# A change to a kernel

A Trainium2 kernel in raw Bass. Each change is traced through the code before it is run; then its result is given, and at the end why.

## The inputs

From the reference program:

~~~python
D_MODEL = 1024
BATCH = 1
SEQ = 256
DEPTH = 2
HEAD_DIM = 64
SWA_HEADS = 6
SWA_KV_HEADS = 2
SWA_WINDOW = 128
SWA_BLOCK = 128
SSD_HEADS = 6
SSD_HEAD_DIM = 64
SSD_D_INNER = SSD_HEADS * SSD_HEAD_DIM
SSD_GROUPS = 2
SSD_STATE = 64
SSD_CONV = 5
SSD_CHUNK = 128
DIFF_HEADS = 4
DIFF_QK_DIM = 32
DIFF_V_DIM = 2 * DIFF_QK_DIM
DIFF_Q_BLOCK = 128
N_ALIBI_HEADS = SWA_HEADS + DIFF_HEADS
A_Q_DIM = SWA_HEADS * HEAD_DIM
A_KV_DIM = SWA_KV_HEADS * HEAD_DIM
SSD_BC_DIM = SSD_GROUPS * SSD_STATE
SSD_CONV_DIM = SSD_D_INNER + 2 * SSD_BC_DIM
SSD_DT_DIM = 2 * SSD_HEADS
DIFF_QK_WIDTH = DIFF_HEADS * 2 * DIFF_QK_DIM
DIFF_V_WIDTH = DIFF_HEADS * DIFF_V_DIM
D_IN = A_Q_DIM + 2 * A_KV_DIM + SSD_D_INNER + SSD_CONV_DIM + SSD_DT_DIM + 2 * DIFF_QK_WIDTH + DIFF_V_WIDTH
D_MIX = A_Q_DIM + SSD_D_INNER + DIFF_V_WIDTH
N_EXPERT_GROUPS = 4
EXPERTS_PER_GROUP = 8
N_EXPERTS = N_EXPERT_GROUPS * EXPERTS_PER_GROUP
EXPERT_TOP_K = 2
D_FF_EXPERT = 512
NORM_EPS = 1e-6
~~~

The reference program's inputs, by name, type and shape:

~~~text
x: float32 [1, 256, 1024]
attn_norm_w: float32 [2, 1024]
w_in: float32 [2, 1024, 2444]
swa_sink: float32 [2, 6]
ssd_conv_w: float32 [2, 5, 640]
ssd_conv_b: float32 [2, 640]
ssd_dt_bias: float32 [2, 2, 6]
ssd_a_log: float32 [2, 2, 6]
ssd_d: float32 [2, 6]
ssd_norm_w: float32 [2, 384]
diff_lambda: float32 [2, 4, 32]
diff_subln_w: float32 [2, 64]
w_out: float32 [2, 1024, 1024]
ffn_norm_w: float32 [2, 1024]
w_router_group: float32 [2, 1024, 4]
b_router_group: float32 [2, 4]
w_router_expert: float32 [2, 1024, 32]
b_router_expert: float32 [2, 32]
w_gate: float32 [2, 32, 1024, 512]
w_up: float32 [2, 32, 1024, 512]
w_down: float32 [2, 32, 512, 1024]
final_norm_w: float32 [1024]
~~~

## The kernel

This version passes the check below. Parts that the changes do not touch are left out, as marked.

~~~python
import math
from contextlib import ExitStack
import concourse.bass as bass
from concourse import mybir
ALU = mybir.AluOpType
ACT = mybir.ActivationFunctionType
AX_X = mybir.AxisListType.X
F32 = mybir.dt.float32
BF16 = mybir.dt.bfloat16
I32 = mybir.dt.int32
P = 128
DEPTH, SEQ, D = 2, 256, 1024
TT = SEQ // P
KC = D // P
EPS = 1e-6
NEG = -1e30
A_H, A_KV, A_D = 6, 2, 64
REP = A_H // A_KV
WINDOW = 128
S_H, S_P, S_N, S_G, TAPS = 6, 64, 64, 2, 5
S_IN = S_H * S_P
S_REP = S_H // S_G
C_H, C_QK, C_V = 4, 32, 64
A_Q, A_K = A_H * A_D, A_KV * A_D
S_CONV = S_IN + 2 * S_G * S_N
CC = S_CONV // P
O_AQ = 0
O_AK = O_AQ + A_Q
O_AV = O_AK + A_K
O_Z = O_AV + A_K
O_XBC = O_Z + S_IN
O_DT = O_XBC + S_CONV
O_CQ = O_DT + 2 * S_H
O_CK = O_CQ + 2 * C_H * C_QK
O_CV = O_CK + 2 * C_H * C_QK
D_IN = O_CV + C_H * C_V
D_MIX = A_Q + S_IN + C_H * C_V
MC = D_MIX // P
SLOPE = [2.0 ** (-8.0 * (i + 1) / (A_H + C_H)) for i in range(A_H + C_H)]
A_SCALE, C_SCALE = A_D ** -0.5, C_QK ** -0.5
W_IN_PIECES = [(O_XBC, 512), (O_XBC + 512, O_CK - O_XBC - 512), (O_AQ, O_AV), (O_AV, O_XBC - O_AV), (O_CK, D_IN - O_CK)]
W_OUT_PIECES = [(0, 512), (512, 512)]
OUT_ROWS = MC // 2
PIECES = len(W_IN_PIECES) + len(W_OUT_PIECES)
PW = 512
NG, EPG = 4, 8
NE = NG * EPG
FF = 512
FC = FF // P
SLOTS = 32
NQ = P // SLOTS
GQ, DQ = FF // NQ, D // NQ
MORE = SEQ // SLOTS - 1
HALF = KC // 2
CHUNK = KC * PW
RING, LATE, REACH = 8, 2, 7
WEIGHTS = ([("in", n) for n in range(len(W_IN_PIECES))] + [("out", n) for n in range(len(W_OUT_PIECES))]
           + [(part, e) for e in range(NE) for part in ("gate", "up", "down")])
PLACE = {c: n for n, c in enumerate(WEIGHTS)}
ALL = [(li, part, n) for li in range(DEPTH) for part, n in WEIGHTS]
K_AN, K_FN, K_CW, K_CB = 0, KC, 2 * KC, 2 * KC + CC * TAPS
NCOL = K_CB + CC
ROWS = 32 + 2 * S_H
R_SN = 0
R_SL = R_SN + S_IN
R_D = R_SL + C_V
R_DTB = R_D + S_H
R_AL = R_DTB + 2 * S_H
R_SK = R_AL + 2 * S_H
R_LP = R_SK + A_H
R_LI = R_LP + 4 * C_QK
R_RB = R_LI + 2
NROW = R_RB + NG + NE
ORDER = """
    sq xT.0 xT.1 xT.2 xT.3 rs par conv.0 xbc.0 xbc.1 silu.0 conv.1 ak conv.2 xbc.2 xbc.3 silu.1 silu.2 conv.3
    xbc.4 aq.0 silu.3 xs.0 conv.4 dt aS.0 silu.4 dta aq.1 xs.1 cum cumT sc.0 aq.2 nm.0 cb.0 cb.1 sc.1 rows.0 pT.0
    seg.0.0 seg.0.1 sc.2 nm.1 xdt row.0.0 row.0.1 aS.1 vz.0 sc.3 seg.1.0 y.0 seg.1.1 row.1.0 row.1.1 seg.2.0 lam
    zs.0 seg.2.1 row.2.0 aS.2 nm.2 cq.0 pT.1 rows.1 y.1 row.2.1 sc.4 vz.1 seg.3.0 nm.3 seg.3.1 y.2 row.3.0
    row.3.1 rows.2 seg.4.0 seg.4.1 row.4.0 row.4.1 ck.0 nm.4 seg.5.0 zs.1 y.3 seg.5.1 cq.1 row.5.0 y.4 row.5.1
    ck.1 pT.2 pT.3 sc.5 cS.0 sc.6 y.5 sc.7 oa.0 pT.4 cv nm.5 oa.1 ybn pT.5 nm.6 yT.0 yT.1 oa.2 pT.6 sc.8 cS.1
    sc.9 sc.10 nm.7 outA.0 sc.11 pT.7 sc.12 nm.8 od.0 outA.1 pT.8 sc.13 outA.2 od.1 pT.9 od.2 od.3 nm.9 outA.3
    ycn cT outB.0 outB.1 outB.2 outB.3 xc2.0 xc2.1 xc2.2 xc2.3 fT.0 fT.1 fT.2 fT.3 sq2 rs2 lg seed route rank hot
    ov xn2
"""
STEPS = [(name, *map(int, index)) for name, *index in (step.split(".") for step in ORDER.split())]
ON_PE = {"xT", "rs", "xbc", "dt", "cq", "aq", "ak", "cum", "xs", "cb", "cumT", "rows", "aS", "cS", "y", "vz", "pT", "ck", "cv", "oa", "od",
         "yT", "cT", "outA", "outB", "fT", "lg", "seed", "rank", "ov"}
ON_DVE = {"xc2", "hot", "sq", "xT", "par", "lam", "dt", "dta", "conv", "silu", "cum", "xdt", "seg", "row", "sc", "nm", "y", "zs", "ybn", "ycn", "sq2", "rs2",
          "lg", "route", "rank", "ov"}
ON_ACT = {"sq", "rs", "par", "lam", "dta", "cumT", "silu", "row", "sc", "vz", "zs", "pT", "ck", "cv", "oa", "od", "yT", "cT", "cq",
          "aq", "ak", "xs", "cb", "sq2", "xn2", "route"}
def shared(step):
    return step[0] in ("xbc", "fT")
def on(engine, step):
    if engine == "pe":
        return step[0] in ON_PE
    if shared(step):
        return (step[1] % 2 == 0) == (engine == "act")
    return step[0] in (ON_DVE if engine == "dve" else ON_ACT)
COUNT = {e: {} for e in ("pe", "act", "dve")}
# ... lines 101 to 104 left out
def piece_of(step):
    kind = step[0]
    if kind in ("outA", "outB"):
        return len(W_IN_PIECES) + (kind == "outB")
    return {"xbc": int(step[-1] == 4), "dt": 1, "cq": 1, "aq": 2, "ak": 2, "vz": 3, "ck": 4, "cv": 4}.get(kind)
USERS = [[step for step in COUNT["pe"] if piece_of(step) == n] for n in range(PIECES)]
FREED_BY = [steps[-1] for steps in USERS]
HT_USERS = [step for step in COUNT["pe"] if piece_of(step) in range(len(W_IN_PIECES))]
LATE_FREED_BY = [("y", S_H - 1), ("outB", NQ - 1)]
def freed_when(li, part, n):
    if part in ("in", "out"):
        return (li, 0, PE_PLACE[FREED_BY[n if part == "in" else len(W_IN_PIECES) + n]])
    return (li, 1 + n, 1 if part == "down" else 0)
# ... lines 118 to 120 left out
    for li, part, n in ALL:
# ... lines 122 to 134 left out
PE_PLACE = {step: i for i, step in enumerate(COUNT["pe"])}
SLOT_OF, HELD_BY = place_chunks()
USES = {c: 1 + sum(SLOT_OF[b] == SLOT_OF[c] for b in ALL[:i]) for i, c in enumerate(ALL)}
def reader(step):
    if shared(step):
        return "act" if step[1] % 2 == 0 else "dve"
    return "dve" if step[0] in ("xT", "dt", "cum", "sc", "y", "lg", "rank", "ov") else "act"
PE_STEPS = list(COUNT["pe"])
FIRST_OUT = PE_STEPS.index(("outA", 0))
AT = {step: i for i, step in enumerate(STEPS)}
HEAD = [i % A_KV * REP + i // A_KV for i in range(A_H)]
def tenants(step):
    if step[0] == "aS":
        return [("sc", A_KV * step[1] + i) for i in range(A_KV)]
    if step[0] == "cS":
        return [("sc", A_H + 4 * step[1] + i) for i in range(4)]
    if step[0] == "rows":
        return [("row", 2 * step[1] + 1, d) for d in range(2)]
    return [step]
def read_at(tenant):
    at = AT[tenant]
    if tenant[0] == "pT" and tenant[1] >= 2:
        h = tenant[1]
        at = max(at, AT["oa", min(h // 2 - 1, 2)] if h < A_H + 2 else AT["od", h - A_H - 2])
    return at
BANK, HELD = {}, {}
# ... lines 161 to 175 left out
def build_encoder(nc, x_in, cols, rows, w_in, w_out, w_router, w_gate, w_up, w_down, final_w, out):
    with ExitStack() as ctx:
        def sem(name):
            return ctx.enter_context(nc.semaphore(name))
        base = [-(-nc.sbuf_base // 64) * 64]
        def sb(name, shape, dt=F32, at=None):
            size = math.prod(shape[1:]) * (2 if dt == BF16 else 4)
            here = at[0] if at is not None else base[0]
            t = nc.alloc_sbuf_tensor_at(name, shape, dt, offset=here)
            (at if at is not None else base)[0] = here + -(-size // 64) * 64
            return t
        x = sb("x", [P, TT, D])
        wr = sb("wr", [P, KC, NG + NE])
        colp = sb("colp", [P, NCOL])
        fnk = sb("fnk", [P, KC])
        rowp = sb("rowp", [P, NROW])
        ident = sb("ident", [P, P])
        upto = sb("upto", [P, P])
        since = sb("since", [P, P])
        before = sb("before", [P, P])
# ... lines 196 to 207 left out
        xn = sb("xn", [P, TT, D], at=q)
# ... lines 209 to 212 left out
        xdt = sb("xdt", [P, 2, TT, S_IN], at=q)
        CBs = [sb("CBs0", [P, TT, SEQ], at=q)]
        q = [late[0] + 4 * (TT * D + TT * S_IN)]
        E = [sb(f"E{i}", [P, 3, P], at=q) for i in range(2)]
# ... lines 217 to 219 left out
        hT = sb("hT", [P, KC, SEQ], at=q)
        mixT = hT
        aqT = sb("aqT", [P, REP, SEQ], at=q)
        akT = sb("akT", [P, SEQ], at=q)
        cqT = sb("cqT", [P, 2, SEQ], at=q)
        ckT = sb("ckT", [P, 2, SEQ], at=q)
        assert q[0] <= arena
        m = [arena]
        PAD = SEQ + TAPS - 1
        xpad = sb("xpad", [P, CC, PAD], at=m)
# ... lines 230 to 232 left out
        cumT = yc
        vz = sb("vz", [P, TT, PW], at=m)
        cv = sb("cv", [P, TT, C_H * C_V], at=m)
        pbuf = [sb(f"pbuf{i}", [P, TT, SEQ], at=m) for i in range(3)]
        ptb = [sb(f"ptb{i}", [P, TT, SEQ], at=m) for i in range(2)]
        tmp = sb("tmp", [P, S_IN], at=m)
        st = sb("st", [P, 32], at=m)
        dts = sb("dts", [P, TT, 2 * S_H], at=m)
        dta = sb("dta", [P, TT, ROWS], at=m)
        sp = sb("sp", [P, 4, TT * 2 * S_H], at=m)
        cum = sb("cum", [P, TT, 3, 2 * S_H], at=m)
# ... lines 244 to 248 left out
        lam = sb("lam", [P, 4], at=m)
# ... lines 250 to 262 left out
        R = sb("R", [P, TT, NE], at=m2)
        W = sb("W", [P, TT, NE], at=m2)
# ... lines 265 to 288 left out
        ps = [ctx.enter_context(nc.psum_tensor(f"ps{i}", [P, 512], F32)) for i in range(8)]
        b_prep, b_gate, b_places, b_y = ps[4], ps[5], ps[6], ps[7]
        done = {e: sem(f"{e}_step_done") for e in ("pe", "act", "dve")}
        consts_ready, x_loaded, params_ready, router_ready = sem("consts_ready"), sem("x_loaded"), sem("params_ready"), sem("router_ready")
# ... lines 293 to 295 left out
                 "down_mm", "y_copied", "combined")
        M = {n: sem(n) for n in names}
        V = {n: sem("extra_" + n) for n in names}
        sums_read_dve, sums_read_act, h_ready = sem("sums_read_dve"), sem("sums_read_act"), sem("h_ready")
        final_act, final_dve, fw_loaded, stored = sem("final_act"), sem("final_dve"), sem("fw_loaded"), sem("stored")
        NCONST = 20
        def nth(li, who, *steps):
            return li * len(COUNT[who]) + max(COUNT[who][step] for step in steps)
        def chunk(li, part, n):
            slot = SLOT_OF[li, part, n]
            return slot, landed[slot], 16 * USES[li, part, n]
        def gate_half(li, e):
            return int(chunk(li, "gate", e)[0] > chunk(li, "up", e)[0]) * GQ
        def passes_before(eng, e):
            return eng.value_load(more[0:1, NE + e:NE + e + 1], min_val=0, max_val=DEPTH * 2 * SEQ // SLOTS)
        def extra_passes(eng, e):
            return eng.value_load(more[0:1, e:e + 1], min_val=0, max_val=MORE)
# ... lines 313 to 346 left out
            def load_params(li):
                sp_.dma_start(colp[:, :], cols[li, :, :]).then_inc(params_ready, 16)
                sp_.dma_start(rowp[:, :], rows[li, :].partition_broadcast(P)).then_inc(params_ready, 16)
            def load_router(li):
                sp_.dma_start(wr[:, :, :], w_router[li, :, :].rearrange("(k p) n -> p k n", p=P)).then_inc(router_ready, 16)
                for b in range(KC):
                    sp_.dma_start(fnk[b::KC, :], cols[li, :, K_FN + b:K_FN + b + 1].rearrange("(k a) o -> a (k o)", k=KC),
                                  allow_slow_non_contiguous=True
                                  ).then_inc(router_ready, 16)
# ... lines 356 to 380 left out
            def put(ins):
                n[0] += 1
                ins.then_inc(consts_ready, 1)
            def sync():
                pool.wait_ge(consts_ready, n[0])
# ... lines 386 to 430 left out
        def _(pe):
            mm, tr = nc.tensor.matmul, nc.tensor.transpose
            pe.wait_ge(ident_ready, 2)
            def gather(S, picks):
                for t in range(TT):
                    for j in range(NQ):
                        last = mm(b_prep[j * SLOTS:(j + 1) * SLOTS, 0:DQ], picks[:, t, :], xh[:, t, j * DQ:(j + 1) * DQ],
                                  start=(t == 0), stop=(t == TT - 1))
                last.then_inc(S["gather_mm"], 1)
            def places(S, weighted):
                for t in range(TT):
                    last = tr(b_places[:, t * P:(t + 1) * P], weighted[:, t, :], ident[:, :])
                last.then_inc(S["places_mm"], 1)
            def hidden(S, tokens, li, e):
                (a, a_signal, a_count), (b, b_signal, b_count) = chunk(li, "gate", e), chunk(li, "up", e)
                low, high = min(a, b), max(a, b)
                pe.wait_ge(a_signal, a_count)
                pe.wait_ge(b_signal, b_count)
                for k in range(KC):
                    for j in range(NQ):
                        o = k * FF + j * GQ
                        last = mm(b_gate[j * SLOTS:(j + 1) * SLOTS, 0:2 * GQ], tokens[:, k, :],
                                  ring[:, low:high + 1:high - low, o:o + GQ], start=(k == 0), stop=(k == KC - 1))
                last.then_inc(S["hidden_mm"], 1)
            def down(S, li, e):
                slot, signal, count = chunk(li, "down", e)
                pe.wait_ge(signal, count)
                for c in range(FC):
                    for j in range(NQ):
                        o = c * D + j * DQ
                        last = mm(b_y[j * SLOTS:(j + 1) * SLOTS, 0:DQ], actT[:, c * SLOTS:(c + 1) * SLOTS],
                                  ring[:, slot, o:o + DQ], start=(c == 0), stop=(c == FC - 1))
                last.then_inc(S["down_mm"], 1)
            def combine(S, places_, y):
                for t in range(TT):
                    for j in range(NQ):
                        r = slice(j * SLOTS, (j + 1) * SLOTS)
                        last = mm(ps[j][:, t * DQ:(t + 1) * DQ], places_[r, t, :], y[r, :],
                                  start=False, stop=False, skip_group_check=True)
                last.then_inc(S["combined"], 1)
            for li in range(DEPTH):
                def piece(n, step=None):
                    part = ("in", n) if n < len(W_IN_PIECES) else ("out", n - len(W_IN_PIECES))
                    slot, signal, count = chunk(li, *part)
                    if step is None or step == USERS[n][0]:
                        pe.wait_ge(signal, count)
                    if part[0] == "out":
                        return ring[:, slot, :].rearrange("p (c n) -> p c n", c=OUT_ROWS)
                    return ring[:, slot, 0:KC * W_IN_PIECES[n][1]].rearrange("p (k n) -> p k n", k=KC)
                for s in STEPS:
# ... lines 481 to 486 left out
                    if kind == "xT":
                        if li == 0:
                            pe.wait_ge(x_loaded, 16)
                        elif s[1] < 2:
                            pe.wait_ge(sums_read_dve, 2 * (li - 1) + s[1] + 1)
                        else:
                            pe.wait_ge(sums_read_act, 2 * (li - 1) + s[1] - 1)
                        for a in range(2):
                            k = 2 * s[1] + a
                            for t in range(TT):
                                last = tr(bank[:, (a * TT + t) * P:(a * TT + t + 1) * P], x[:, t, k * P:(k + 1) * P], ident[:, :])
                    elif kind == "rs":
                        pe.wait_ge(done["dve"], nth(li, "dve", ("sq",)))
                        for t in range(TT):
                            last = mm(bank[:, t * P:(t + 1) * P], st[:, TT + t:TT + t + 1].broadcast_to([P, P]), ident[:, :],
                                      start=True, stop=True)
                    elif kind in ("xbc", "cq", "aq", "ak", "ck"):
                        w = piece(piece_of(s), s)
                        c = s[1] if len(s) > 1 else 0
                        for k in range(KC):
                            if s == HT_USERS[0]:
                                pe.wait_ge(h_ready, li * KC + k + 1)
                            if kind == "xbc":
                                lhs = w[:, k, (c % 4) * P:(c % 4 + 1) * P]
                            elif kind == "cq":
# ... lines 512 to 551 left out
                    elif kind == "cb":
                        pe.wait_ge(done["dve"], nth(li, "dve", ("silu", 3), ("silu", 4)))
                        r = slice(s[1] * S_N, (s[1] + 1) * S_N)
                        for t in range(TT):
# ... lines 556 to 562 left out
                    elif kind == "rows":
                        if s[1] == 0:
                            pe.wait_ge(done["act"], nth(li, "act", ("cumT",)))
                        for a in range(2):
                            for d in range(2):
# ... lines 568 to 571 left out
                    elif kind == "y":
                        h = s[1]
                        pe.wait_ge(done["dve"], nth(li, "dve", ("row", h, 0), ("row", h, 1), ("xdt",)))
                        hs = slice(h * S_P, (h + 1) * S_P)
                        f, b = E[0], E[1]
                        for t, terms in ((0, ((f, 0, 0), (b, 0, 0), (b, 1, 1))), (1, ((f, 2, 1), (b, 2, 1), (f, 1, 0)))):
                            for n, (e, blk, src) in enumerate(terms):
                                last = mm(bank[:, t * S_P:(t + 1) * S_P], e[:, blk, :], xdt[:, 0 if e is f else 1, src, hs],
                                          start=(n == 0), stop=(n == 2))
                    elif kind == "aS":
                        pe.wait_ge(done["act"], nth(li, "act", ("aq", s[1]), ("ak",)))
                        for t in range(TT):
                            for g in range(A_KV):
                                r = slice(g * A_D, (g + 1) * A_D)
                                last = mm(ps[BANK["sc", A_KV * s[1] + g]][:, t * SEQ:(t + 1) * SEQ],
                                          aqT[r, s[1], t * P:(t + 1) * P], akT[r, :], start=True, stop=True)
                    elif kind == "cS":
                        pe.wait_ge(done["act"], nth(li, "act", ("cq", s[1]), ("ck", s[1])))
                        for t in range(TT):
                            for i in range(4):
                                r = slice(i * C_QK, (i + 1) * C_QK)
                                last = mm(ps[BANK["sc", A_H + 4 * s[1] + i]][:, t * SEQ:(t + 1) * SEQ],
                                          cqT[r, s[1], t * P:(t + 1) * P], ckT[r, s[1], :], start=True, stop=True)
                    elif kind == "pT":
                        h = s[1]
                        pe.wait_ge(done["dve"], nth(li, "dve", ("nm", h)))
                        pb = pbuf[(h if h < A_H else A_H + 2 * (h - A_H)) % 3]
                        for kc in range(TT):
# ... lines 600 to 602 left out
                    elif kind == "oa":
                        c = s[1]
                        pe.wait_ge(done["act"], nth(li, "act", ("pT", 2 * c), ("pT", 2 * c + 1)))
                        pe.wait_ge(done["act"], nth(li, "act", ("vz", 0), ("vz", 1)))
                        for g in range(A_KV):
                            half = HEAD[A_KV * c + g] % 2
# ... lines 609 to 611 left out
                    elif kind == "od":
                        h = s[1]
                        pe.wait_ge(done["act"], nth(li, "act", ("pT", A_H + h), ("cv",)))
                        for t in range(TT):
                            for kc in range(TT):
# ... lines 617 to 729 left out
        def _(act):
            A = nc.scalar.activation
# ... lines 732 to 734 left out
            def act_tanh(S, li, e, n):
                act.wait_ge(S["hidden_mm"], n)
                o = gate_half(li, e)
                A(th[:, :], b_gate[:, o:o + GQ], ACT.Tanh, scale=0.5).then_inc(S["tanh_ready"], 1)
            def y_copy(S, y, n):
                act.wait_ge(S["down_mm"], n)
                A(y[:, :], b_y[:, 0:DQ], ACT.Copy).then_inc(S["y_copied"], 1)
            def places_copy(S, to, n):
                act.wait_ge(S["places_mm"], n)
                A(to[:, :, :].rearrange("p t c -> p (t c)"), b_places[:, 0:SEQ], ACT.Copy).then_inc(S["places_copied"], 1)
            for li in range(DEPTH):
                if li > 0:
                    act.wait_ge(sums_read_dve, 2 * li)
                for s in STEPS:
                    if not on("act", s):
# ... lines 750 to 753 left out
                    if kind in ON_PE:
                        act.wait_ge(done["pe"], nth(li, "pe", s))
                    if kind == "sq":
                        last = A(xn[:, 1, :], x[:, 1, :], ACT.Square, accum_out=st[:, 1:2])
                    elif kind == "sq2":
                        act.wait_ge(done["dve"], nth(li, "dve", ("xc2", NQ - 1)))
                        last = A(squares[:, 0, :], xh[:, 0, :], ACT.Square, accum_out=st2[:, 0:1])
                    elif kind == "rs":
                        last = A(xn[:, 0, 0:SEQ], bank[:, 0:SEQ], ACT.Copy)
                    elif kind == "xn2":
                        act.wait_ge(done["dve"], nth(li, "dve", ("rs2",)))
                        A(fnw[:, :], colp[:, K_FN:K_FN + KC], ACT.Copy)
                        act.wait_ge(done["pe"], nth(li, "pe", ("fT", KC // 2 - 1)))
                        for t in range(TT):
                            last = A(xh[:, t, :], xh[:, t, :], ACT.Copy, scale=st2[:, TT + t:TT + t + 1])
                    elif kind == "par":
                        act.wait_ge(params_ready, (li + 1) * 16 * 2)
                        last = A(aneg[:, :], rowp[:, R_AL:R_AL + 2 * S_H], ACT.Exp)
                    elif kind == "lam":
                        act.wait_ge(done["dve"], nth(li, "dve", ("par",)))
                        last = A(lam[:, 2:4], lam[:, 0:2], ACT.Exp)
                    elif kind == "dta":
                        act.wait_ge(done["dve"], nth(li, "dve", ("dt",)))
                        last = A(sp[:, 2, :], sp[:, 1, :], ACT.Exp)
                    elif kind == "xbc":
                        last = A(xpad[:, s[1], TAPS // 2:TAPS // 2 + SEQ], bank[:, 0:SEQ], ACT.Copy)
                    elif kind == "silu":
                        act.wait_ge(done["dve"], nth(li, "dve", ("conv", s[1]), *([("silu", s[1] - 1)] if s[1] else [])))
                        last = A(tmp[:, 0:SEQ], xc[:, s[1], :], ACT.Tanh)
                    elif kind == "cq":
                        last = A(cqT[:, s[1], :], bank[:, 0:SEQ], ACT.Copy)
                    elif kind == "aq":
                        last = A(aqT[:, s[1], :], bank[:, 0:SEQ], ACT.Copy)
                    elif kind == "ak":
                        last = A(akT[:, :], bank[:, 0:SEQ], ACT.Copy)
                    elif kind == "ck":
                        last = A(ckT[:, s[1], :], bank[:, 0:SEQ], ACT.Copy)
                    elif kind == "cb":
                        last = A(CBs[s[1]][:, :, :].rearrange("p a b -> p (a b)"), bank[:, :], ACT.Copy)
                    elif kind == "xs":
                        last = A(xtok[:, s[1], :], bank[:, 0:S_IN], ACT.Copy)
                    elif kind == "vz":
                        last = A(vz[:, s[1], :], bank[:, :], ACT.Copy)
                    elif kind == "cv":
                        last = A(cv[:, :, :].rearrange("p t n -> p (t n)"), bank[:, :], ACT.Copy)
                    elif kind == "zs":
                        act.wait_ge(done["dve"], nth(li, "dve", *(("silu", c) for c in range(CC)), *([("zs", 0)] if s[1] else [])))
                        last = A(tmp[:, :], vz[:, s[1], A_K:], ACT.Tanh, scale=0.5)
                    elif kind == "cumT":
                        last = A(cumT[0:ROWS, :, :].rearrange("p d t -> p (d t)"), bank[0:ROWS, :], ACT.Copy)
                    elif kind == "row":
                        _, h, d = s
                        act.wait_ge(done["dve"], nth(li, "dve", ("seg", h, d)))
                        seg_rows, off = ps[BANK["row", h | 1, d]], h % 2 * SEQ + (1 - d) * P
                        A(E[d][:, 1, :], seg_rows[:, off:off + P], ACT.Exp, bias=cum[:, d, 2, d * S_H + h:d * S_H + h + 1])
                        last = A(E[d][:, 0:3:2, :], E[d][:, 0:3:2, :], ACT.Exp)
                    elif kind == "sc":
                        u = s[1]
                        act.wait_ge(done["dve"], nth(li, "dve", ("sc", u)))
                        pb = pbuf[u % 3]
                        for t in range(TT):
# ... lines 815 to 818 left out
                    elif kind == "pT":
                        h = s[1]
                        if h >= 2:
                            if h < A_H:
                                act.wait_ge(done["pe"], nth(li, "pe", ("oa", h // 2 - 1)))
                            elif h < A_H + 2:
                                act.wait_ge(done["pe"], nth(li, "pe", ("oa", 2)))
                            else:
                                act.wait_ge(done["pe"], nth(li, "pe", ("od", h - A_H - 2)))
                        last = A(ptb[h % 2][:, :, :].rearrange("p a b -> p (a b)"), bank[:, :], ACT.Copy)
                    elif kind == "oa":
# ... lines 830 to 878 left out
        def _(dve):
            v = nc.vector
            dve.wait_ge(x_loaded, 16)
            def rsqrt(s, n, scale):
                val, y, a, b = (s[:, i * n:(i + 1) * n] for i in range(4))
                dve.drain()
                v.tensor_scalar(val, val, scale, EPS, ALU.mult, ALU.add)
                dve.drain()
                v.tensor_scalar(a.bitcast(I32), val.bitcast(I32), 1, None, ALU.logical_shift_right)
                dve.drain()
                v.tensor_scalar(y.bitcast(I32), a.bitcast(I32), -1.0, 1597463007.0, ALU.mult, ALU.add)
                for _ in range(3):
                    dve.drain()
                    v.tensor_tensor(a, y, y, ALU.mult)
                    dve.drain()
                    v.scalar_tensor_tensor(b, a, -0.5, val, ALU.mult, ALU.mult)
                    dve.drain()
                    last = v.scalar_tensor_tensor(y, b, 1.5, y, ALU.add, ALU.mult)
                return last
            def prep(picks, weighted, rank0, e, S):
                both = [P, TT, SLOTS]
                v.tensor_tensor(picks[:, :, :], rank0.unsqueeze(1).broadcast_to(both),
                                R[:, :, e:e + 1].broadcast_to(both), ALU.is_equal).then_inc(S["prep_ready"], 1)
                dve.drain()
                four = [P, TT, NQ, SLOTS]
                return v.tensor_tensor(weighted[:, :, :].rearrange("p t (j s) -> p t j s", j=NQ),
                                       picks[:, :, :].unsqueeze(2).broadcast_to(four),
                                       W[:, :, e:e + 1].unsqueeze(3).broadcast_to(four), ALU.mult).then_inc(S["prep_ready"], 1)
            def activate(S, li, e, n):
                dve.wait_ge(S["tanh_ready"], n)
                o = gate_half(li, e)
                v.scalar_tensor_tensor(gu[:, :], th[:, :], 1.0, b_gate[:, o:o + GQ], ALU.add, ALU.mult)
                dve.drain()
                v.scalar_tensor_tensor(actv[:, :], gu[:, :], 0.5, b_gate[:, GQ - o:2 * GQ - o], ALU.mult, ALU.mult)
                dve.drain()
                v.transpose(actT[:, :].rearrange("p (c s) -> p c s", c=FC), actv[:, :].rearrange("p (q c) -> p c q", c=FC)
                            ).then_inc(S["actT_ready"], 1)
            def tokens_ready(S, to, n):
                dve.wait_ge(S["gather_mm"], n)
                v.transpose(xraw[:, :, :], b_prep[:, 0:DQ].rearrange("p (q k) -> p k q", k=KC))
                dve.drain()
                v.tensor_tensor(to[:, :, :], xraw[:, :, :], fnw[:, :].unsqueeze(2).broadcast_to([P, KC, SLOTS]), ALU.mult
                                ).then_inc(S["xg_ready"], 1)
            for li in range(DEPTH):
                if li > 0:
                    dve.wait_ge(sums_read_act, 2 * li)
                for s in STEPS:
                    if not on("dve", s):
# ... lines 927 to 931 left out
                        dve.wait_ge(done["pe"], nth(li, "pe", s))
                    if kind == "sq":
                        v.scalar_tensor_tensor(xn[:, 0, :], x[:, 0, :], 1.0, x[:, 0, :], ALU.mult, ALU.mult,
                                               accum_out=st[:, 0:1])
                        dve.wait_ge(done["act"], nth(li, "act", ("sq",)))
                        last = rsqrt(st, TT, 1.0 / D)
                    elif kind == "sq2":
                        last = v.scalar_tensor_tensor(squares[:, 1, :], xh[:, 1, :], 1.0, xh[:, 1, :], ALU.mult, ALU.mult,
                                                      accum_out=st2[:, 1:2])
                    elif kind == "rs2":
                        dve.wait_ge(done["act"], nth(li, "act", ("sq2",)))
                        last = rsqrt(st2, TT, 1.0 / D)
                    elif kind == "xc2":
                        j = s[1]
                        cs = slice(j * DQ, (j + 1) * DQ)
                        dve.wait_ge(done["pe"], nth(li, "pe", ("outB", j)))
                        last = v.tensor_tensor(xh[:, :, cs], ps[j][:, :].rearrange("p (t c) -> p t c", t=TT), x[:, :, cs], ALU.add)
                    elif kind == "xT":
                        dve.wait_ge(done["act"], nth(li, "act", ("rs",)))
                        if s[1] == 0:
                            dve.wait_ge(params_ready, (li + 1) * 16 * 2)
                        for a in range(2):
                            k = 2 * s[1] + a
                            last = v.scalar_tensor_tensor(hT[:, k, :], bank[:, a * SEQ:(a + 1) * SEQ], colp[:, K_AN + k:K_AN + k + 1],
                                                          xn[:, 0, 0:SEQ], ALU.mult, ALU.mult)
                            last.then_inc(h_ready, 1)
                        last = v.memset(st[:, 31:32], 0.0)
                    elif kind == "par":
                        dve.wait_ge(consts_ready, NCONST)
                        dve.wait_ge(done["act"], nth(li, "act", ("par",)))
                        v.tensor_scalar(taps[:, :], colp[:, K_CW:NCOL], 0.5, None, ALU.mult)
                        v.tensor_scalar(nsink[:, :], rowp[:, R_SK:R_SK + A_H], -1.0, None, ALU.mult)
# ... lines 964 to 970 left out
                        v.tensor_scalar(aneg[:, :], aneg[:, :], -1.0, None, ALU.mult)
                        dve.drain()
                        last = v.tensor_reduce(lam[:, 0:2], lpt[:, :, :], AX_X, ALU.add)
                    elif kind == "xbc":
                        last = v.tensor_copy(xpad[:, s[1], TAPS // 2:TAPS // 2 + SEQ], bank[:, 0:SEQ])
                    elif kind == "dt":
                        n = 2 * S_H
                        z, a, b, c = (sp[:, i, :] for i in range(4))
                        v.tensor_tensor(sp[:, 0, :].rearrange("p (t n) -> p t n", t=TT),
                                        bank[:, 0:TT * n].rearrange("p (t n) -> p t n", t=TT),
                                        rowp[:, R_DTB:R_DTB + n].unsqueeze(1).broadcast_to([P, TT, n]), ALU.add)
                        dve.drain()
                        last = v.scalar_tensor_tensor(a, z, -1.0, z, ALU.mult, ALU.min)
                    elif kind == "conv":
                        c = s[1]
                        dve.wait_ge(done["act" if c % 2 == 0 else "dve"], nth(li, "act" if c % 2 == 0 else "dve", ("xbc", c)))
                        k, kb = c * TAPS, CC * TAPS + c
                        v.tensor_scalar(xc[:, c, :], xpad[:, c, 0:SEQ], taps[:, k:k + 1], taps[:, kb:kb + 1], ALU.mult, ALU.add)
                        for j in range(1, TAPS):
# ... lines 990 to 1000 left out
                    elif kind == "lam":
                        dve.wait_ge(done["act"], nth(li, "act", ("lam",)))
                        last = v.tensor_scalar(lam[:, 0:1], lam[:, 3:4], lam[:, 2:3], rowp[:, R_LI:R_LI + 1],
                                    ALU.subtract, ALU.subtract)
                    elif kind == "dta":
                        dve.wait_ge(done["act"], nth(li, "act", ("dta",)))
                        n = 2 * S_H
                        z, a, u, c = (sp[:, i, :] for i in range(4))
# ... lines 1009 to 1162 left out
                        def first_of(one_hot, vals, top, score, key, k):
                            dve.drain()
                            v.tensor_tensor(score, vals, top.unsqueeze(2).broadcast_to([P, TT, k]), ALU.is_equal)
                            dve.drain()
                            v.tensor_tensor(score, score, tie[:, 0:k].unsqueeze(1).broadcast_to([P, TT, k]), ALU.mult)
                            dve.drain()
                            v.reduce_max(key, score, AX_X)
                            dve.drain()
                            return v.tensor_tensor(one_hot, score, key.unsqueeze(2).broadcast_to([P, TT, k]), ALU.is_equal)
# ... lines 1172 to 1260 left out
def kernel(**inputs):
# ... lines 1262 to 1270 left out
    lam = np.array([[li, 1.0 - li] for li in lambda_init], dtype=np.float32)
    flat = lambda v: v.reshape(DEPTH, -1)
    rows = np.concatenate([a["ssd_norm_w"], a["diff_subln_w"], a["ssd_d"], flat(a["ssd_dt_bias"]), flat(a["ssd_a_log"]),
                           a["swa_sink"], flat(a["diff_lambda"]), lam, a["b_router_group"], a["b_router_expert"]], axis=1)
    router = np.concatenate([a["w_router_group"], a["w_router_expert"]], axis=2)
    w_in = a["w_in"]
    aq = w_in[:, :, O_AQ:O_AK].reshape(DEPTH, D, A_KV, REP, A_D).transpose(0, 1, 3, 2, 4).reshape(DEPTH, D, A_Q)
# ... lines 1278 to 1282 left out
    for name, v in given.items():
        v = np.ascontiguousarray(v)
        arrays[f"in_{name}"] = v
        args.append(nc.dram_tensor(f"in_{name}", v.shape, mybir.dt.from_np(v.dtype), kind="ExternalInput").ap())
    args.append(nc.dram_tensor("out", (1, SEQ, D), F32, kind="ExternalOutput").ap())
# ... lines 1288 to 1290 left out
~~~

## The check

Each version is built for the chip and then run in the instruction-level simulator with its race detector on. The run must end, and the outputs must be finite and agree with the reference within bounds. A version can fail by a data race, a semaphore race, a deadlock, NaN or inf, wrong values, a read of memory that it has not written, or a refusal by the build. The simulator fills memory that was never written with NaN and refuses most reads of bytes that still belong to an earlier tile.

## Change 1, to the kernel above

~~~diff
--- before.py
+++ after.py
@@ -72,25 +72,26 @@
 R_RB = R_LI + 2
 NROW = R_RB + NG + NE
 ORDER = """
-    sq xT.0 xT.1 xT.2 xT.3 rs par conv.0 xbc.0 xbc.1 silu.0 conv.1 ak conv.2 xbc.2 xbc.3 silu.1 silu.2 conv.3
-    xbc.4 aq.0 silu.3 xs.0 conv.4 dt aS.0 silu.4 dta aq.1 xs.1 cum cumT sc.0 aq.2 nm.0 cb.0 cb.1 sc.1 rows.0 pT.0
-    seg.0.0 seg.0.1 sc.2 nm.1 xdt row.0.0 row.0.1 aS.1 vz.0 sc.3 seg.1.0 y.0 seg.1.1 row.1.0 row.1.1 seg.2.0 lam
-    zs.0 seg.2.1 row.2.0 aS.2 nm.2 cq.0 pT.1 rows.1 y.1 row.2.1 sc.4 vz.1 seg.3.0 nm.3 seg.3.1 y.2 row.3.0
-    row.3.1 rows.2 seg.4.0 seg.4.1 row.4.0 row.4.1 ck.0 nm.4 seg.5.0 zs.1 y.3 seg.5.1 cq.1 row.5.0 y.4 row.5.1
-    ck.1 pT.2 pT.3 sc.5 cS.0 sc.6 y.5 sc.7 oa.0 pT.4 cv nm.5 oa.1 ybn pT.5 nm.6 yT.0 yT.1 oa.2 pT.6 sc.8 cS.1
-    sc.9 sc.10 nm.7 outA.0 sc.11 pT.7 sc.12 nm.8 od.0 outA.1 pT.8 sc.13 outA.2 od.1 pT.9 od.2 od.3 nm.9 outA.3
-    ycn cT outB.0 outB.1 outB.2 outB.3 xc2.0 xc2.1 xc2.2 xc2.3 fT.0 fT.1 fT.2 fT.3 sq2 rs2 lg seed route rank hot
-    ov xn2
+    sq xT.0 xT.1 xT.2 xT.3 par xbc.0 conv.0 rs xbc.1 silu.0 conv.1 ak xbc.2 conv.2 xbc.3
+    silu.1 silu.2 conv.3 xbc.4 aq.0 silu.3 xs.0 conv.4 dt aS.0 silu.4 dta aq.1 xs.1 cum cumT
+    sc.0 aq.2 nm.0 cb.0 cb.1 sc.1 rows.0 pT.0 seg.0.0 seg.0.1 sc.2 nm.1 xdt row.0.0 row.0.1 aS.1
+    vz.0 sc.3 seg.1.0 y.0 seg.1.1 row.1.0 row.1.1 seg.2.0 lam zs.0 seg.2.1 row.2.0 aS.2 nm.2 cq.0 pT.1
+    rows.1 y.1 row.2.1 sc.4 vz.1 seg.3.0 nm.3 seg.3.1 y.2 row.3.0 row.3.1 rows.2 seg.4.0 seg.4.1 row.4.0 row.4.1
+    ck.0 nm.4 seg.5.0 zs.1 y.3 seg.5.1 cq.1 row.5.0 y.4 row.5.1 ck.1 pT.2 pT.3 sc.5 cS.0 sc.6
+    y.5 sc.7 oa.0 pT.4 cv nm.5 oa.1 ybn pT.5 nm.6 yT.0 yT.1 oa.2 pT.6 sc.8 cS.1
+    sc.9 sc.10 nm.7 outA.0 sc.11 pT.7 sc.12 nm.8 od.0 outA.1 pT.8 sc.13 outA.2 od.1 pT.9 od.2
+    od.3 nm.9 outA.3 ycn cT outB.0 outB.1 outB.2 outB.3 xc2.0 xc2.1 xc2.2 xc2.3 fT.0 fT.1 fT.2
+    fT.3 sq2 rs2 lg seed route rank hot ov xn2
 """
 STEPS = [(name, *map(int, index)) for name, *index in (step.split(".") for step in ORDER.split())]
 ON_PE = {"xT", "rs", "xbc", "dt", "cq", "aq", "ak", "cum", "xs", "cb", "cumT", "rows", "aS", "cS", "y", "vz", "pT", "ck", "cv", "oa", "od",
          "yT", "cT", "outA", "outB", "fT", "lg", "seed", "rank", "ov"}
-ON_DVE = {"xc2", "hot", "sq", "xT", "par", "lam", "dt", "dta", "conv", "silu", "cum", "xdt", "seg", "row", "sc", "nm", "y", "zs", "ybn", "ycn", "sq2", "rs2",
+ON_DVE = {"xc2", "hot", "sq", "xbc", "cq", "aq", "ak", "ck", "par", "lam", "dt", "dta", "conv", "silu", "cum", "xdt", "seg", "row", "sc", "nm", "y", "zs", "ybn", "ycn", "sq2", "rs2",
           "lg", "route", "rank", "ov"}
-ON_ACT = {"sq", "rs", "par", "lam", "dta", "cumT", "silu", "row", "sc", "vz", "zs", "pT", "ck", "cv", "oa", "od", "yT", "cT", "cq",
-          "aq", "ak", "xs", "cb", "sq2", "xn2", "route"}
+ON_ACT = {"sq", "rs", "par", "lam", "dta", "cumT", "silu", "row", "sc", "vz", "zs", "pT", "cv", "oa", "od", "yT", "cT",
+          "xT", "xs", "cb", "sq2", "xn2", "route"}
 def shared(step):
-    return step[0] in ("xbc", "fT")
+    return step[0] == "fT"
 def on(engine, step):
     if engine == "pe":
         return step[0] in ON_PE
@@ -138,7 +139,7 @@
 def reader(step):
     if shared(step):
         return "act" if step[1] % 2 == 0 else "dve"
-    return "dve" if step[0] in ("xT", "dt", "cum", "sc", "y", "lg", "rank", "ov") else "act"
+    return "dve" if step[0] in ("xbc", "cq", "aq", "ak", "ck", "dt", "cum", "sc", "y", "lg", "rank", "ov") else "act"
 PE_STEPS = list(COUNT["pe"])
 FIRST_OUT = PE_STEPS.index(("outA", 0))
 AT = {step: i for i, step in enumerate(STEPS)}
@@ -237,6 +238,8 @@
         ptb = [sb(f"ptb{i}", [P, TT, SEQ], at=m) for i in range(2)]
         tmp = sb("tmp", [P, S_IN], at=m)
         st = sb("st", [P, 32], at=m)
+        root = sb("root", [P, 4 * TT], at=m)
+        root_row = sb("root_row", [P, SEQ], at=m)
         dts = sb("dts", [P, TT, 2 * S_H], at=m)
         dta = sb("dta", [P, TT, ROWS], at=m)
         sp = sb("sp", [P, 4, TT * 2 * S_H], at=m)
@@ -296,7 +299,7 @@
                  "down_mm", "y_copied", "combined")
         M = {n: sem(n) for n in names}
         V = {n: sem("extra_" + n) for n in names}
-        sums_read_dve, sums_read_act, h_ready = sem("sums_read_dve"), sem("sums_read_act"), sem("h_ready")
+        sums_read_dve, sums_read_act = sem("sums_read_dve"), sem("sums_read_act")
         final_act, final_dve, fw_loaded, stored = sem("final_act"), sem("final_dve"), sem("fw_loaded"), sem("stored")
         NCONST = 20
         def nth(li, who, *steps):
@@ -498,14 +501,14 @@
                     elif kind == "rs":
                         pe.wait_ge(done["dve"], nth(li, "dve", ("sq",)))
                         for t in range(TT):
-                            last = mm(bank[:, t * P:(t + 1) * P], st[:, TT + t:TT + t + 1].broadcast_to([P, P]), ident[:, :],
+                            last = mm(bank[:, t * P:(t + 1) * P], root[:, TT + t:TT + t + 1].broadcast_to([P, P]), ident[:, :],
                                       start=True, stop=True)
                     elif kind in ("xbc", "cq", "aq", "ak", "ck"):
                         w = piece(piece_of(s), s)
                         c = s[1] if len(s) > 1 else 0
                         for k in range(KC):
                             if s == HT_USERS[0]:
-                                pe.wait_ge(h_ready, li * KC + k + 1)
+                                pe.wait_ge(done["act"], nth(li, "act", ("xT", k // 2)))
                             if kind == "xbc":
                                 lhs = w[:, k, (c % 4) * P:(c % 4 + 1) * P]
                             elif kind == "cq":
@@ -579,14 +582,14 @@
                                 last = mm(bank[:, t * S_P:(t + 1) * S_P], e[:, blk, :], xdt[:, 0 if e is f else 1, src, hs],
                                           start=(n == 0), stop=(n == 2))
                     elif kind == "aS":
-                        pe.wait_ge(done["act"], nth(li, "act", ("aq", s[1]), ("ak",)))
+                        pe.wait_ge(done["dve"], nth(li, "dve", ("aq", s[1]), ("ak",)))
                         for t in range(TT):
                             for g in range(A_KV):
                                 r = slice(g * A_D, (g + 1) * A_D)
                                 last = mm(ps[BANK["sc", A_KV * s[1] + g]][:, t * SEQ:(t + 1) * SEQ],
                                           aqT[r, s[1], t * P:(t + 1) * P], akT[r, :], start=True, stop=True)
                     elif kind == "cS":
-                        pe.wait_ge(done["act"], nth(li, "act", ("cq", s[1]), ("ck", s[1])))
+                        pe.wait_ge(done["dve"], nth(li, "dve", ("cq", s[1]), ("ck", s[1])))
                         for t in range(TT):
                             for i in range(4):
                                 r = slice(i * C_QK, (i + 1) * C_QK)
@@ -754,12 +757,18 @@
                     if kind in ON_PE:
                         act.wait_ge(done["pe"], nth(li, "pe", s))
                     if kind == "sq":
-                        last = A(xn[:, 1, :], x[:, 1, :], ACT.Square, accum_out=st[:, 1:2])
+                        last = A(xn[:, 1, :], x[:, 1, :], ACT.Square, accum_out=root[:, 1:2])
                     elif kind == "sq2":
                         act.wait_ge(done["dve"], nth(li, "dve", ("xc2", NQ - 1)))
                         last = A(squares[:, 0, :], xh[:, 0, :], ACT.Square, accum_out=st2[:, 0:1])
                     elif kind == "rs":
-                        last = A(xn[:, 0, 0:SEQ], bank[:, 0:SEQ], ACT.Copy)
+                        last = A(root_row[:, :], bank[:, 0:SEQ], ACT.Copy)
+                    elif kind == "xT":
+                        if s[1] == 0:
+                            act.wait_ge(params_ready, (li + 1) * 16 * 2)
+                        for a in range(2):
+                            k = 2 * s[1] + a
+                            last = A(hT[:, k, :], bank[:, a * SEQ:(a + 1) * SEQ], ACT.Copy, scale=colp[:, K_AN + k:K_AN + k + 1])
                     elif kind == "xn2":
                         act.wait_ge(done["dve"], nth(li, "dve", ("rs2",)))
                         A(fnw[:, :], colp[:, K_FN:K_FN + KC], ACT.Copy)
@@ -775,27 +784,20 @@
                     elif kind == "dta":
                         act.wait_ge(done["dve"], nth(li, "dve", ("dt",)))
                         last = A(sp[:, 2, :], sp[:, 1, :], ACT.Exp)
-                    elif kind == "xbc":
-                        last = A(xpad[:, s[1], TAPS // 2:TAPS // 2 + SEQ], bank[:, 0:SEQ], ACT.Copy)
                     elif kind == "silu":
                         act.wait_ge(done["dve"], nth(li, "dve", ("conv", s[1]), *([("silu", s[1] - 1)] if s[1] else [])))
                         last = A(tmp[:, 0:SEQ], xc[:, s[1], :], ACT.Tanh)
-                    elif kind == "cq":
-                        last = A(cqT[:, s[1], :], bank[:, 0:SEQ], ACT.Copy)
-                    elif kind == "aq":
-                        last = A(aqT[:, s[1], :], bank[:, 0:SEQ], ACT.Copy)
-                    elif kind == "ak":
-                        last = A(akT[:, :], bank[:, 0:SEQ], ACT.Copy)
-                    elif kind == "ck":
-                        last = A(ckT[:, s[1], :], bank[:, 0:SEQ], ACT.Copy)
                     elif kind == "cb":
                         last = A(CBs[s[1]][:, :, :].rearrange("p a b -> p (a b)"), bank[:, :], ACT.Copy)
                     elif kind == "xs":
                         last = A(xtok[:, s[1], :], bank[:, 0:S_IN], ACT.Copy)
                     elif kind == "vz":
-                        last = A(vz[:, s[1], :], bank[:, :], ACT.Copy)
+                        act.wait_ge(done["dve"], nth(li, "dve", ("sq",)))
+                        last = A(vz[:, s[1], :], bank[:, :], ACT.Copy, scale=root[:, TT + s[1]:TT + s[1] + 1])
                     elif kind == "cv":
-                        last = A(cv[:, :, :].rearrange("p t n -> p (t n)"), bank[:, :], ACT.Copy)
+                        act.wait_ge(done["dve"], nth(li, "dve", ("sq",)))
+                        for t in range(TT):
+                            last = A(cv[:, t, :], bank[:, t * C_H * C_V:(t + 1) * C_H * C_V], ACT.Copy, scale=root[:, TT + t:TT + t + 1])
                     elif kind == "zs":
                         act.wait_ge(done["dve"], nth(li, "dve", *(("silu", c) for c in range(CC)), *([("zs", 0)] if s[1] else [])))
                         last = A(tmp[:, :], vz[:, s[1], A_K:], ACT.Tanh, scale=0.5)
@@ -932,9 +934,9 @@
                         dve.wait_ge(done["pe"], nth(li, "pe", s))
                     if kind == "sq":
                         v.scalar_tensor_tensor(xn[:, 0, :], x[:, 0, :], 1.0, x[:, 0, :], ALU.mult, ALU.mult,
-                                               accum_out=st[:, 0:1])
+                                               accum_out=root[:, 0:1])
                         dve.wait_ge(done["act"], nth(li, "act", ("sq",)))
-                        last = rsqrt(st, TT, 1.0 / D)
+                        last = rsqrt(root, TT, 1.0 / D)
                     elif kind == "sq2":
                         last = v.scalar_tensor_tensor(squares[:, 1, :], xh[:, 1, :], 1.0, xh[:, 1, :], ALU.mult, ALU.mult,
                                                       accum_out=st2[:, 1:2])
@@ -946,16 +948,6 @@
                         cs = slice(j * DQ, (j + 1) * DQ)
                         dve.wait_ge(done["pe"], nth(li, "pe", ("outB", j)))
                         last = v.tensor_tensor(xh[:, :, cs], ps[j][:, :].rearrange("p (t c) -> p t c", t=TT), x[:, :, cs], ALU.add)
-                    elif kind == "xT":
-                        dve.wait_ge(done["act"], nth(li, "act", ("rs",)))
-                        if s[1] == 0:
-                            dve.wait_ge(params_ready, (li + 1) * 16 * 2)
-                        for a in range(2):
-                            k = 2 * s[1] + a
-                            last = v.scalar_tensor_tensor(hT[:, k, :], bank[:, a * SEQ:(a + 1) * SEQ], colp[:, K_AN + k:K_AN + k + 1],
-                                                          xn[:, 0, 0:SEQ], ALU.mult, ALU.mult)
-                            last.then_inc(h_ready, 1)
-                        last = v.memset(st[:, 31:32], 0.0)
                     elif kind == "par":
                         dve.wait_ge(consts_ready, NCONST)
                         dve.wait_ge(done["act"], nth(li, "act", ("par",)))
@@ -971,19 +963,21 @@
                         v.tensor_scalar(aneg[:, :], aneg[:, :], -1.0, None, ALU.mult)
                         dve.drain()
                         last = v.tensor_reduce(lam[:, 0:2], lpt[:, :, :], AX_X, ALU.add)
-                    elif kind == "xbc":
-                        last = v.tensor_copy(xpad[:, s[1], TAPS // 2:TAPS // 2 + SEQ], bank[:, 0:SEQ])
+                    elif kind in ("xbc", "cq", "aq", "ak", "ck"):
+                        dve.wait_ge(done["act"], nth(li, "act", ("rs",)))
+                        to = {"xbc": lambda c: xpad[:, c, TAPS // 2:TAPS // 2 + SEQ], "cq": lambda c: cqT[:, c, :],
+                              "aq": lambda c: aqT[:, c, :], "ak": lambda: akT[:, :], "ck": lambda c: ckT[:, c, :]}[kind](*s[1:])
+                        last = v.tensor_tensor(to, bank[:, 0:SEQ], root_row[:, :], ALU.mult)
                     elif kind == "dt":
                         n = 2 * S_H
                         z, a, b, c = (sp[:, i, :] for i in range(4))
-                        v.tensor_tensor(sp[:, 0, :].rearrange("p (t n) -> p t n", t=TT),
-                                        bank[:, 0:TT * n].rearrange("p (t n) -> p t n", t=TT),
-                                        rowp[:, R_DTB:R_DTB + n].unsqueeze(1).broadcast_to([P, TT, n]), ALU.add)
+                        for t in range(TT):
+                            v.scalar_tensor_tensor(sp[:, 0, t * n:(t + 1) * n], bank[:, t * n:(t + 1) * n], root[:, TT + t:TT + t + 1],
+                                                   rowp[:, R_DTB:R_DTB + n], ALU.mult, ALU.add)
                         dve.drain()
                         last = v.scalar_tensor_tensor(a, z, -1.0, z, ALU.mult, ALU.min)
                     elif kind == "conv":
                         c = s[1]
-                        dve.wait_ge(done["act" if c % 2 == 0 else "dve"], nth(li, "act" if c % 2 == 0 else "dve", ("xbc", c)))
                         k, kb = c * TAPS, CC * TAPS + c
                         v.tensor_scalar(xc[:, c, :], xpad[:, c, 0:SEQ], taps[:, k:k + 1], taps[:, kb:kb + 1], ALU.mult, ALU.add)
                         for j in range(1, TAPS):
~~~

### Trace

Step 1. The hunks, in order.
- ORDER: `par` comes before `rs`; `xbc.0 conv.0 rs xbc.1` replaces `rs par conv.0 xbc.0`; `xbc.2` precedes `conv.2`.
- ON_DVE gains xbc, cq, aq, ak, ck and loses xT; ON_ACT gains xT and loses cq, aq, ak, ck. `shared` keeps only fT.
- `reader`: the five projections go to dve, xT to act.
- New SBUF: `root` [P, 8] fp32 and `root_row` [P, 256] fp32.
- Semaphore `h_ready` is removed.
- PE `rs` reads `root`; the first hT user waits on ACT xT; aS and cS wait on DVE.
- ACT: sq accumulates into `root`; rs writes `root_row`; xT writes hT unnormalised; vz and cv scale by `root`.
- DVE: the xT branch goes; five projections multiply by `root_row`; dt scales by `root`; the conv wait goes.

Step 2. Is the algebra still right? The old hT[k, token] was x·w·r[token]. The new hT omits r, and r is constant along the contraction. Users of hT by `piece_of` are xbc, dt, cq, aq, ak, vz, ck and cv. xbc, cq, aq, ak and ck have tokens on the free axis, so `root_row` [P, 256] multiplies 256 columns. vz, cv and dt have tokens on partitions, so `root[:, TT + t]` is the per-partition factor. cv splits its bank into 0:256 and 256:512. dt computes bank·root + bias, with the bias unscaled. All eight are covered.

Step 3. Contents of `root`. `rsqrt(root, 2, 1/D)` takes val = 0:2, y = 2:4, a = 4:6, b = 6:8, exactly the 8 columns. Column 0 is written by DVE's accumulator, column 1 by ACT's, with `dve.wait_ge(done["act"], ... ("sq",))` and then a drain. y at `TT + t` is columns 2 and 3, as PE and ACT read them. The rs matmul gives sum over p of root[p]·ident[p, n] = root[n] on every partition, which is the row needed.

Step 4. Operand rules. A VectorE instruction may take one PSUM tensor input: bank is PSUM, `root_row` is SBUF, and dt pairs a PSUM bank with SBUF rowp. All start at partition 0. ACT Copy with a [P, 1] scale is the form already used in xn2. ACT and DVE may both read PSUM. Growth is 64 + 1024 bytes per partition; the total cannot be formed from the printed lines.

Step 5. Could the new order deadlock? PE runs xT.0..3, xbc.0, rs. Its xbc.0 at k = 0, 3, 7 waits for ACT xT.0, xT.1, xT.3. ACT runs sq, xT.0..3, par, rs; xT waits for PE xT and parameters, and none of these waits for DVE's xbc. PE rs waits for DVE sq, which waits for ACT sq, first on ACT. DVE then runs par (after ACT par) and xbc.0, which waits for ACT rs. That chain ends at PE rs, so there is no cycle here.

Step 6. One further edge could close a cycle: DVE xbc.0 waits for a step later in STEPS. If rs were placed in xbc.0's bank, PE rs would wait for DVE xbc.0. Six tenants precede or include rs, for eight banks, so reuse is not forced within this opening; the allocation lines are left out and cannot be checked.

Step 7. First hT readers. Each ACT xT issues two activations and the last should carry the step count. ACT is strict FIFO, and `k // 2` maps k = 0,1 to xT.0 and k = 6,7 to xT.3. Later PE users follow xbc.0, which has waited through xT.3. Nothing printed still needs `h_ready`.

Step 8. Layer 1 reuse. ACT starts with `act.wait_ge(sums_read_dve, 2 * li)` and DVE with `sums_read_act, 2 * li`. For li = 1 both reach 2 before hT, root or `root_row` is rewritten. Layer 0's DVE reads of `root_row` end at ck.1, and DVE's own later sums signal covers them. PE's read of root was followed by ACT rs waiting on PE. colp in ACT xT waits for 64 at li = 1, with the first xT.

Step 9. aS waits for DVE aq.s and ak; cS for DVE cq.s and ck.s. `nth` takes the larger count, so either order works. For aS.0, ak and aq.0 precede it on DVE; for cS.1, cq.1 and ck.1 precede. vz and cv wait for DVE `sq`, after the last rsqrt instruction. dt reads root on DVE itself, with par's drain lying between.

Step 10. The removed conv wait. DVE now writes `xpad[:, 0, 2:258]` in xbc.0 and next runs conv.0, reading `xpad[:, 0, 0:256]`. The Trainium skill's VectorE page warns that queue order and the automatic pipeline flush do not make a same-engine read-after-write safe; a tail can be stale. With neither a wait nor an explicit drain between, conv.0 would be a race on every run. The printed branches contain neither, so the answer depends on the start of the DVE loop, lines 927 to 931, which are left out.

Step 11. What do printed lines say about that loop head? On ACT, vz.0 writes `vz[:, 0, :]` and zs.0 reads `vz[:, s[1], A_K:]`. Its printed wait is on DVE silu only. Between them ACT runs sc.3, row.1.0, row.1.1 and lam, whose printed waits name DVE steps that do not wait for ACT vz.0. The base passed a detector with that dependence, which suggests an ordering instruction at ACT's step start. The DVE head has the same number of hidden lines before `if kind in ON_PE`. DVE branches also put `dve.drain()` between dependent instructions but not first in par or dt. This is an inference, not a closure: the old odd conv did name a DVE wait, and that is the contrary sign.

Step 12. Other conv cases: xbc.1, silu.0, conv.1; xbc.2, conv.2; xbc.3, silu.1, silu.2, conv.3; xbc.4, aq.0, silu.3, conv.4. conv.2 is adjacent like conv.0 and has the same answer. Consts and taps: par waits `consts_ready` and has a drain after writing taps, before xbc.0.

Step 13. Weighing. Values, operands, cross-engine waits and layer reuse hold. The riskiest access is conv.0's read of xpad right after xbc.0; no printed line closes it, and only an ordering instruction in the hidden loop head would. The vz-to-zs dependence makes such a head likelier than not. The second risk is the bank chosen for rs. The forecast is a pass, with a data race at conv.0 as the main alternative.

Verdict before the run: it passes the check (chance of passing: 74 in 100).

### Result

The version passed the check.

## Why change 1 passed

A near version read memory that it had not written, or went out of bounds:

~~~text
RuntimeError: Attempt to read data for sbuf tensor xpad_80 (id: 37) accessed memory that's partially uninitialized
~~~

From that version to this one:

~~~diff
--- before.py
+++ after.py
@@ -73,13 +73,14 @@
 NROW = R_RB + NG + NE
 ORDER = """
-    sq xT.0 xT.1 xT.2 xT.3 xbc.0 rs par conv.0 xbc.1 silu.0 conv.1 ak conv.2 xbc.2 xbc.3 silu.1 silu.2 conv.3
-    xbc.4 aq.0 silu.3 xs.0 conv.4 dt aS.0 silu.4 dta aq.1 xs.1 cum cumT sc.0 aq.2 nm.0 cb.0 cb.1 sc.1 rows.0 pT.0
-    seg.0.0 seg.0.1 sc.2 nm.1 xdt row.0.0 row.0.1 aS.1 vz.0 sc.3 seg.1.0 y.0 seg.1.1 row.1.0 row.1.1 seg.2.0 lam
-    zs.0 seg.2.1 row.2.0 aS.2 nm.2 cq.0 pT.1 rows.1 y.1 row.2.1 sc.4 vz.1 seg.3.0 nm.3 seg.3.1 y.2 row.3.0
-    row.3.1 rows.2 seg.4.0 seg.4.1 row.4.0 row.4.1 ck.0 nm.4 seg.5.0 zs.1 y.3 seg.5.1 cq.1 row.5.0 y.4 row.5.1
-    ck.1 pT.2 pT.3 sc.5 cS.0 sc.6 y.5 sc.7 oa.0 pT.4 cv nm.5 oa.1 ybn pT.5 nm.6 yT.0 yT.1 oa.2 pT.6 sc.8 cS.1
-    sc.9 sc.10 nm.7 outA.0 sc.11 pT.7 sc.12 nm.8 od.0 outA.1 pT.8 sc.13 outA.2 od.1 pT.9 od.2 od.3 nm.9 outA.3
-    ycn cT outB.0 outB.1 outB.2 outB.3 xc2.0 xc2.1 xc2.2 xc2.3 fT.0 fT.1 fT.2 fT.3 sq2 rs2 lg seed route rank hot
-    ov xn2
+    sq xT.0 xT.1 xT.2 xT.3 par xbc.0 conv.0 rs xbc.1 silu.0 conv.1 ak xbc.2 conv.2 xbc.3
+    silu.1 silu.2 conv.3 xbc.4 aq.0 silu.3 xs.0 conv.4 dt aS.0 silu.4 dta aq.1 xs.1 cum cumT
+    sc.0 aq.2 nm.0 cb.0 cb.1 sc.1 rows.0 pT.0 seg.0.0 seg.0.1 sc.2 nm.1 xdt row.0.0 row.0.1 aS.1
+    vz.0 sc.3 seg.1.0 y.0 seg.1.1 row.1.0 row.1.1 seg.2.0 lam zs.0 seg.2.1 row.2.0 aS.2 nm.2 cq.0 pT.1
+    rows.1 y.1 row.2.1 sc.4 vz.1 seg.3.0 nm.3 seg.3.1 y.2 row.3.0 row.3.1 rows.2 seg.4.0 seg.4.1 row.4.0 row.4.1
+    ck.0 nm.4 seg.5.0 zs.1 y.3 seg.5.1 cq.1 row.5.0 y.4 row.5.1 ck.1 pT.2 pT.3 sc.5 cS.0 sc.6
+    y.5 sc.7 oa.0 pT.4 cv nm.5 oa.1 ybn pT.5 nm.6 yT.0 yT.1 oa.2 pT.6 sc.8 cS.1
+    sc.9 sc.10 nm.7 outA.0 sc.11 pT.7 sc.12 nm.8 od.0 outA.1 pT.8 sc.13 outA.2 od.1 pT.9 od.2
+    od.3 nm.9 outA.3 ycn cT outB.0 outB.1 outB.2 outB.3 xc2.0 xc2.1 xc2.2 xc2.3 fT.0 fT.1 fT.2
+    fT.3 sq2 rs2 lg seed route rank hot ov xn2
 """
 STEPS = [(name, *map(int, index)) for name, *index in (step.split(".") for step in ORDER.split())]
~~~

`conv` on DVE reads `xpad[:, c, 0:SEQ]`. The change moves the even `xbc` copies to DVE, where the odd ones already ran, and deletes `dve.wait_ge(done["act" if c % 2 == 0 else "dve"], ...)`. In the passing kernel, ORDER put `conv.0` before `xbc.0` and `conv.2` before `xbc.2`. That worked because ACT wrote those even pieces and DVE waited for it. With both steps on DVE, only their places in ORDER put the write first.

The near version still has `conv.1 ak conv.2 xbc.2`. DVE issues `conv.2`'s read of `xpad[:, 2, 0:256]` before `xbc.2` writes columns 2 to 257. The message names `xpad` and calls it "partially uninitialized". The pair is `conv.2` against `xbc.2` in layer 0, since every other `xbc` already precedes its `conv` there. The new ORDER has `xbc.0 conv.0`, `xbc.2 conv.2` and `xbc.4` ahead of `conv.4`, which puts each write first.

Issue order does not complete the write: the Trainium skill's VectorE page says a same-engine read-after-write needs a semaphore or similar separation. No printed line separates the adjacent steps; whatever does must stand in left-out lines. The rule against unwritten reads comes from the message.

The trace in hindsight. The forecast was right. Steps 10 and 12 found the deciding place, the `xpad` read after the deleted wait. Between them they listed each `xbc` ahead of its `conv`, but treated the matter only as pipeline visibility and never said that the old `conv.2 xbc.2` order had become fatal. Steps 10 to 13 rested on the left-out head of the DVE loop, and step 11 guessed its content from vz and zs; the pass supports some ordering there without showing the line. Step 6 left the bank for `rs` open, and the pass closes that for the simulator. It likewise settles the open space total of step 4. Whether the adjacent steps are safe on the chip is not run.

To carry over. When a producer moves onto its consumer's engine and the wait between them is deleted, compare their places in the step order for every index. A consumer listed first was safe only through that wait.
